# A change to a kernel

A Trainium2 kernel in raw Bass. Each change is traced through the code before it is run; then its result is given, and at the end why.

## The inputs

From the reference program:

~~~python
D_MODEL = 1024
BATCH = 1
SEQ = 256
DEPTH = 2
P_DIM = 256
NORM_EPS = 1e-6
MLA_HEADS = 8
MLA_Q_RANK = 384
MLA_KV_RANK = 256
MLA_NOPE = 64
MLA_ROPE = 32
MLA_V = 64
ROPE_THETA = 10000.0
Q_BLOCK = 128
DIL_CONFIGS = ((128, 1), (512, 4), (2048, 16))
DIL_GROUPS = len(DIL_CONFIGS)
DIL_HEADS_PER_GROUP = 8
DIL_HEADS = DIL_GROUPS * DIL_HEADS_PER_GROUP
DIL_HEAD_DIM = 64
DIL_WIDTH = DIL_HEADS * DIL_HEAD_DIM
D_FF = 3584
N_EXPERTS = 8
TOP_K = 2
D_EXPERT = 3584
N_DENSE_LAYERS = (DEPTH + 1) // 2
N_MOE_LAYERS = DEPTH // 2
IN_WIDTHS = (MLA_Q_RANK, MLA_KV_RANK, MLA_ROPE, DIL_WIDTH, DIL_WIDTH, DIL_WIDTH, D_MODEL, D_MODEL)
D_IN = sum(IN_WIDTHS)
kernel_name = "hybrid_mla_dilated_moe_ple"
_drawn_inputs = setup_inputs
def setup_inputs(seed: int = 0) -> dict:
    key = jax.random.key(seed)
    keys = jax.random.split(key, 32)
    counter = iter(range(32))
    nk = lambda: keys[next(counter)]
    w = lambda shape, fan_in: jax.random.normal(nk(), shape, jnp.float32) * (fan_in ** -0.5)
    gain = lambda shape: 1.0 + 0.05 * jax.random.normal(nk(), shape, jnp.float32)
    start = jax.random.randint(nk(), (BATCH, 1), 0, 1024, dtype=jnp.int32)
    positions = start + jnp.arange(SEQ, dtype=jnp.int32)[None, :]
    return {
        "x": jax.random.normal(nk(), (BATCH, SEQ, D_MODEL), jnp.float32),
        "p": jax.random.normal(nk(), (DEPTH, BATCH, SEQ, P_DIM), jnp.float32),
        "positions": positions,
        "attn_norm": gain((DEPTH, D_MODEL)),
        "w_in": w((DEPTH, D_MODEL, D_IN), D_MODEL),
        "q_norm": gain((DEPTH, MLA_Q_RANK)),
        "w_uq": w((DEPTH, MLA_Q_RANK, MLA_HEADS * (MLA_NOPE + MLA_ROPE)), MLA_Q_RANK),
        "kv_norm": gain((DEPTH, MLA_KV_RANK)),
        "w_ukv": w((DEPTH, MLA_KV_RANK, MLA_HEADS * (MLA_NOPE + MLA_V)), MLA_KV_RANK),
        "w_br_mla": w((DEPTH, MLA_HEADS * MLA_V, D_MODEL), MLA_HEADS * MLA_V),
        "w_br_dil": w((DEPTH, DIL_HEADS_PER_GROUP * DIL_HEAD_DIM, D_MODEL), DIL_HEADS_PER_GROUP * DIL_HEAD_DIM),
        "w_out": w((DEPTH, D_MODEL, D_MODEL), D_MODEL),
        "ffn_norm": gain((DEPTH, D_MODEL)),
        "dense_w_gate": w((N_DENSE_LAYERS, D_MODEL, D_FF), D_MODEL),
        "dense_w_up": w((N_DENSE_LAYERS, D_MODEL, D_FF), D_MODEL),
        "dense_w_down": w((N_DENSE_LAYERS, D_FF, D_MODEL), D_FF),
        "router_w": w((N_MOE_LAYERS, D_MODEL, N_EXPERTS), D_MODEL),
        "router_b": 0.01 * jax.random.normal(nk(), (N_MOE_LAYERS, N_EXPERTS), jnp.float32),
        "moe_w_gate": w((N_MOE_LAYERS, N_EXPERTS, D_MODEL, D_EXPERT), D_MODEL),
        "moe_w_up": w((N_MOE_LAYERS, N_EXPERTS, D_MODEL, D_EXPERT), D_MODEL),
        "moe_w_down": w((N_MOE_LAYERS, N_EXPERTS, D_EXPERT, D_MODEL), D_EXPERT),
        "ple_norm": gain((DEPTH, D_MODEL)),
        "ple_w_gate": w((DEPTH, D_MODEL, D_MODEL), D_MODEL),
        "ple_w_proj": w((DEPTH, P_DIM, D_MODEL), P_DIM),
        "final_norm": gain((D_MODEL,)),
    }
def setup_inputs(seed=0):
    import zlib
    import numpy as np
    out = dict(_drawn_inputs(seed))
    spreads = {}
    factors = {'q_norm': 4.904, 'kv_norm': 3.171, 'router_b': 22.25, 'ple_norm': 3.361}
    for name, (base, spread) in spreads.items():
        noise = np.random.default_rng([zlib.crc32(name.encode()), seed]).standard_normal(out[name].shape)
        drawn = base * np.exp(spread * noise) if base else spread * noise
        out[name] = __import__('jax').numpy.asarray(drawn.astype(out[name].dtype))
    for name, factor in factors.items():
        out[name] = (out[name] * factor).astype(out[name].dtype)
    return out
~~~

## The kernel

This version passes the check below. Parts that the changes do not touch are left out, as marked.

~~~python
from contextlib import ExitStack
import numpy as np
import concourse.bass as bass
from concourse import mybir
F32 = mybir.dt.float32
F32R = mybir.dt.float32r
I32 = mybir.dt.int32
U32 = mybir.dt.uint32
ALU = mybir.AluOpType
ACT = mybir.ActivationFunctionType
AX = mybir.AxisListType
P = 128
D = 1024
S = 256
T = S // P
KD = D // P
CH = 512
EPS = 1e-6
QR, KVR, ROPE, NOPE, VD, MH = 384, 256, 32, 64, 64, 8
HQK = NOPE + ROPE
LAT = QR + KVR
# ... lines 22 to 25 left out
NF = FF // CH
NE = 8
PD = 256
BIG = 1e30
SLAB, UNIT = 2048, 1024
RAW, RING = 6, 4
UPF = 12
UPE = UPF * NF
LW = 336
U_L, U_V, U_UQ, U_UKV, U_Q, U_K = 0, 8, 20, 24, 26, 38
U_G, U_B, U_O, U_FF = 50, 66, 74, 82
# ... lines 37 to 46 left out
RANK = 6
# ... lines 48 to 53 left out
NB = NB_M + len(DIL_BATCHES)
# ... lines 55 to 68 left out
def trunk_kernel(nc, x, p, positions, attn_norm, q_norm, kv_norm, ffn_norm, router_w, router_b, ple_norm,
                 final_norm, stream, out):
    ctx = ExitStack()
    with ctx:
# ... lines 73 to 77 left out
        def at(name, shape, dtype, offset):
            return nc.alloc_sbuf_tensor_at(name, shape, dtype=dtype, offset=offset)
# ... lines 80 to 91 left out
        lo = sb("lo", [P, RING, UNIT], F32R)
        xs = sb("xs", [P, T, D])
        hT_hi = sb("hT_hi", [P, KD, S], F32R)
        hT_lo = sb("hT_lo", [P, KD, S], F32R)
# ... lines 96 to 101 left out
        iota = sb("iota", [P, P])
        cmask = sb("cmask", [P, 256])
        dist = sb("dist", [P, DG, 256])
        upper = sb("upper", [P, P], F32R)
        ones = sb("ones", [P, P], F32R)
        cos = sb("cos", [P, T, 16])
        sin = sb("sin", [P, T, 16])
        ss = sb("ss", [P, 8])
# ... lines 110 to 142 left out
        hnat = at("hnat", [P, T, D], F32, Tr)
        junk = at("junk", [P, 4, CH], F32, Tr + 8192)
# ... lines 145 to 169 left out
        hn_hi = at("hn_hi", [P, T, D], F32R, Dr)
        hn_lo = at("hn_lo", [P, T, D], F32R, Dr + 8192)
# ... lines 172 to 184 left out
        sel = at("sel", [P, T, P], F32R, Dr + 40960)
        selT = at("selT", [P, S], F32R, Dr + 41984)
        rt0 = Dr + 43008
        rw = at("rw", [P, KD, NE], F32, rt0)
        rw_hl = at("rw_hl", [P, KD, 2, NE], F32R, rt0 + 256)
        rb = at("rb", [P, NE], F32, rt0 + 768)
        lg = at("lg", [P, T, NE], F32, rt0 + 800)
        mx8 = at("mx8", [P, T, 8], F32, rt0 + 864)
        ix8 = at("ix8", [P, T, 8], U32, rt0 + 928)
        ixf = at("ixf", [P, T, 8], F32, rt0 + 992)
        oh1 = at("oh1", [P, T, NE], F32, rt0 + 1056)
        oh2 = at("oh2", [P, T, NE], F32, rt0 + 1120)
        mask = at("mask", [P, T, NE], F32R, rt0 + 1184)
# ... lines 198 to 203 stand in the diff
        pairs = at("pairs", [2 * NE, NE], F32, rt0 + 3072)
        npass = at("npass", [1, 1], I32, rt0 + 1472)
        gtok = at("gtok", [P, T, 2], F32, rt0 + 1504)
        gcur = at("gcur", [P, 1], F32, rt0 + 1536)
        toki = at("toki", [P, T], I32, rt0 + 1568)
        dump = at("dump", [P, 1], F32, rt0 + 1600)
# ... lines 210 to 219 left out
        ps = ctx.enter_context(nc.psum_tensor("ps", [P, 8, CH], F32))
        def sem(name):
            return ctx.enter_context(nc.semaphore(name))
# ... lines 223 to 229 left out
        gain_in, glat_in, p_in, rw_in = sem("gain_in"), sem("glat_in"), sem("p_in"), sem("rw_in")
# ... lines 231 to 241 left out
        class Layer:
            def __init__(self, name, index):
                self.n1, self.nl, self.n2, self.n3 = (Norm(4 * index + k) for k in range(4))
                self.ev_act = sem(name + "ev_act")
                self.ev_vec = sem(name + "ev_vec")
# ... lines 247 to 273 left out
                self.pout = sem(name + "pout")
        layers = [Layer(f"l{i}", i) for i in range(2)]
        nfin = Norm(8)
        GAINS = [n for y in layers for n in (y.n1, y.n2, y.n3)] + [nfin]
        f_sigd, f_t1, f_actd, f_tr, f_hi, f_lo, f_xadd = (sem("ff_" + n) for n in
                                                          ("sig", "t1", "act", "tr", "hi", "lo", "xadd"))
        (r_w, r_log, r_v, r_sg, r_msk, r_rank, r_np, hn_h, hn_l) = (sem("r_" + n) for n in (
            "w", "log", "v", "sg", "msk", "rank", "np", "hnh", "hnl"))
        r_lgt, r_fold, r_tot, hnf_ok = sem("r_lgt"), sem("r_fold"), sem("r_tot"), sem("hnf_ok")
        (e_sigd, e_t1, e_actd, e_tr, e_hi, e_lo, e_sel, e_gath, e_hsh, e_hsl, e_st, e_stev, e_yhi, e_ylo,
# ... lines 284 to 289 stand in the diff
            "tok", "step", "meta", "found", "gate", "ht", "nh", "nl", "y"))
        out_done, fin_act, fin_vec = sem("out_done"), sem("fin_act"), sem("fin_vec")
        def tok_blocks(dst, n):
# ... lines 293 to 303 left out
        groups = [(h, t) for h in range(2) for t in range(T)]
# ... lines 305 to 309 left out
        def lat_groups(dst):
            ds, banks = [], []
# ... lines 312 to 319 left out
        def unit_views(u, src, dst):
            i = 1 if u >= LBASE[1] else 0
            off, h = u - LBASE[i], u % 2
            slab, slot = src[:, (u // 2) % RAW, :], dst[:, u % RING, :]
# ... lines 324 to 371 left out
        def _(g):
# ... lines 373 to 381 left out
            def link(ins):
                gl[0] += 1
                ins.then_inc(g_link, 1)
                g.wait_ge(g_link, gl[0])
# ... lines 386 to 492 left out
            for i in range(2):
# ... lines 494 to 510 left out
                for t in range(T):
                    link(g.tensor_copy(knat[:, t, :, NOPE:HQK], krope[:, t, :].unsqueeze(1).to_broadcast([P, MH, ROPE])))
                g.sem_inc(y.rope_k, 1)
                g.wait_ge(y.nl.hn, y.nl.g + 4)
                if i == 0:
                    g.dma_start(glat[:, 0:QR], q_norm[1].partition_broadcast(P)).then_inc(glat_in, 16)
                    g.dma_start(glat[:, QR:LAT], kv_norm[1].partition_broadcast(P)).then_inc(glat_in, 16)
# ... lines 518 to 523 stand in the diff
                    link(power(y.n2))
                    g.tensor_tensor(r2[:], rx[:, y.n2.k, :], rx[:, y.n2.k, :], ALU.mult).then_inc(y.n2.rs, 1)
                else:
                    power(y.n2).then_inc(y.n2.rs, 1)
                g.wait_ge(y.n2.hn, y.n2.g + 4)
# ... lines 529 to 531 left out
                g.wait_ge(y.n3.hn, y.n3.g + 4)
# ... lines 533 to 536 left out
        def _(a):
            cur = [0]
            def split_to(n, dyn=0, de=0, kinds=None):
                while cur[0] < n:
                    u = cur[0]
                    s = u // 2
                    if u == 0:
                        a.wait_ge(raw0_in, 16)
                    else:
                        a.wait_ge(raw_in[s % RAW], 16 * (s // RAW + 1) + de)
                    a.wait_ge(used, dyn + u + 1)
                    src, dst = unit_views(u, raw, hi)
                    a.activation(dst, src, ACT.Copy).then_inc(hi_done, 1)
                    cur[0] += 1
# ... lines 551 to 553 left out
            def square(n, h, sem=None, base=0):
                for j in (2 * h, 2 * h + 1):
# ... lines 556 to 560 left out
                    a.activation(junk[:, j, :], xs[:, t, CH * h:CH * h + CH], ACT.Square,
                                 accum_out=ss[:, j:j + 1]).then_inc(n.sq, 1)
# ... lines 563 to 566 left out
            def hT_round(n, h):
                dsts, banks = hT_groups(hT_hi)
                for j in (2 * h, 2 * h + 1):
                    a.wait_ge(n.tr, n.g + j + 1)
                    a.activation(dsts[j], banks[j], ACT.Copy).then_inc(n.hi, 1)
            def scale_ready(n):
                a.wait_ge(n.rs, n.k + 1)
            def col(n, t):
                return rx[:, n.k, t:t + 1]
            def done(u, dyn=0):
                a.wait_ge(used, dyn + u + 1 + US0)
            def attn(i, dyn=0, de=0):
                y, b = layers[i], LBASE[i]
                kw = dict(dyn=dyn, de=de)
# ... lines 581 to 589 left out
                for h, bank in ((1, 4), (0, 2)):
                    for t in range(T):
                        a.activation(lat[:, t, LW * h:LW * h + LW], ps[:, bank + t, 0:LW], ACT.Copy,
                                     scale=col(y.n1, t)).then_inc(y.ev_act, 1)
                a.wait_ge(y.ev_act, 4)
                square_lat(y.nl)
                for j in range(3):
# ... lines 597 to 601 left out
                    for t in range(T):
                        a.activation(vd[:, t, CH * j:CH * j + CH], ps[:, 2 * (j % 2) + t, :], ACT.Copy,
                                     scale=col(y.n1, t)).then_inc(y.ev_act, 1)
# ... lines 605 to 633 left out
                def exps(n):
# ... lines 635 to 639 left out
                    for h in range(nh):
                        v = pr[:, n % 2, h * w:h * w + w]
                        ins = a.activation(v, v, ACT.Exp, bias=nmax[:, n % 2, h:h + 1],
                                           accum_out=sums[:, n % 4, h:h + 1])
# ... lines 644 to 664 left out
                def gate_evac(j, func, sig):
                    done(b + U_G + 4 * j + 3)
                    for t in range(T):
                        a.activation(gates[:, j // 2, t, CH * (j % 2):CH * (j % 2) + CH], ps[:, GATE_BANKS[t], :], func,
                                     scale=col(y.n1, t)).then_inc(sig, 1)
# ... lines 670 to 715 left out
                his, banks = hT_groups(hT_hi)
                for h in range(2):
                    split_to(b + U_B + 10 + 2 * h, **kw)
                    for j in (2 * h, 2 * h + 1):
                        a.wait_ge(y.mtr, j + 1)
                        a.activation(his[j], banks[j], ACT.Copy).then_inc(y.mhi, 1)
                if i == 1:
# ... lines 723 to 735 stand in the diff
                a.activation(tok_blocks(peT_hi, 2), pe_blocks(i), ACT.Copy).then_inc(y.phi, 1)
            def ple_gate(i, c, dyn=0):
                y, b = layers[i], PLG0[i]
                done(b + 4 * c + 3, dyn)
                scale_ready(y.n3)
                for t in range(T):
                    a.activation(psg[:, t, CH * c:CH * c + CH], ps[:, 4 + 2 * c + t, :], ACT.Sigmoid,
                                 scale=col(y.n3, t)).then_inc(y.pev_act, 1)
            def proj_out(c):
                done(PROJ0[1] + c)
                for t in range(T):
                    a.activation(pp[c][:, t, :], ps[:, PROJ_BANKS[c][t], :], ACT.Copy).then_inc(layers[1].pout, 1)
            attn(0)
            b = FF0[0]
            def f_sigmoid(u, dyn, n):
                a.wait_ge(used, dyn + u + 1 + US0)
                a.activation(f_sig[:, 0, :], ps[:, 0, :], ACT.Sigmoid, scale=col(layers[0].n2, 0))
                a.activation(f_sig[:, 1, :], ps[:, 1, :], ACT.Sigmoid, scale=col(layers[0].n2, 1)).then_inc(f_sigd, 1)
            def f_round(n):
                a.wait_ge(f_tr, n)
                a.activation(tok_blocks(faT_hi, 4), pair_blocks(6), ACT.Copy).then_inc(f_hi, 1)
# ... lines 757 to 788 left out
            hT_round(n1, 0)
            split_to(g0 + 11)
            ple_gate(0, 1)
            square(n1, 1)
            split_to(g0 + 12)
# ... lines 794 to 811 stand in the diff
            with a.Fori(0, npv) as q:
                dq = q * (UPE * NE)
                rq = q * (16 * 7 * NE)
                def gather_round():
                    for h in range(2):
                        a.wait_ge(e_gath, q * 4 + (h + 1))
                        a.activation(hs_hi[:, 4 * h:4 * h + 4, :], ps[:, 6 + h, :].rearrange("p (k s) -> p k s", s=P),
                                     ACT.Copy).then_inc(e_hsh, 1)
                def rows_round(halves):
                    for h in range(2):
                        a.wait_ge(e_ht, halves + h + 1)
                        a.activation(hs_hi[:, 4 * h:4 * h + 4, :], ps[:, 6 + h, :].rearrange("p (k s) -> p k s", s=P),
                                     ACT.Copy).then_inc(e_nh, 1)
                def step(ub, dyn, dr, ch, sel_t=False, metas=None, kept=None, ysc=(), ex=None, halves=None):
                    cur[0] = ub
                    if 1 in ysc:
                        split_to(ub + 3, dyn, dr)
                        y_out(1, ub - 1, dyn, ex)
                    split_to(ub + 5, dyn, dr)
                    a.wait_ge(e_tr, ch)
                    a.activation(eaT_hi[:], ps[:, 6, :].rearrange("p (k s) -> p k s", s=P), ACT.Copy).then_inc(e_hi, 1)
                    split_to(ub + 7, dyn, dr)
                    a.wait_ge(e_actd, ch + 1)
                    done(ub + 3, dyn)
                    a.activation(e_sig[:], ps[:, 0, :], ACT.Sigmoid).then_inc(e_sigd, 1)
                    split_to(ub + 10, dyn, dr)
                    if sel_t:
                        a.wait_ge(e_st, q + 1)
                        a.activation(selT[:], ps[:, 7, 0:S], ACT.Copy).then_inc(e_stev, 1)
                    if metas is not None:
                        if kept is not None:
                            a.wait_ge(e_gate, kept)
                        a.wait_ge(e_meta, metas)
                        a.activation(found[:], ps[:, 7, 0:2], ACT.Copy).then_inc(e_found, 1)
                    if 0 in ysc:
                        y_out(0, ub + 5, dyn, ex)
                    split_to(ub + 12, dyn, dr)
                    if halves is not None:
                        rows_round(halves)
# ... lines 851 to 890 left out
            kw = dict(dyn=dyn, de=de)
# ... lines 892 to 908 left out
        def _(v):
            cur = [0]
            vl = [0]
            def link(ins):
                vl[0] += 1
                ins.then_inc(v_link, 1)
                v.wait_ge(v_link, vl[0])
            def split_to(n, dyn=0):
                while cur[0] < n:
                    u = cur[0]
                    v.wait_ge(hi_done, dyn + u + 1)
                    src, h = unit_views(u, raw, hi)
                    _, dst = unit_views(u, raw, lo)
                    v.tensor_tensor(dst, src, h, ALU.subtract).then_inc(lo_done, 1)
                    cur[0] += 1
            def done(u, dyn=0):
                v.wait_ge(used, dyn + u + 1 + US0)
# ... lines 926 to 936 left out
            def x_gain(n, j):
                h, t = groups[j][0], groups[j][1]
                c = slice(CH * h, CH * h + CH)
                v.tensor_tensor(hnat[:, t, c], xs[:, t, c], gain[:, c], ALU.mult).then_inc(n.hn, 1)
# ... lines 941 to 943 left out
            def mean_square(n):
                v.wait_ge(n.sq, n.g + 2)
                link(v.tensor_scalar(part[:], ss[:, 0:2], 1.0 / D, EPS, ALU.mult, ALU.add))
                v.wait_ge(n.sq, n.g + 4)
                v.scalar_tensor_tensor(out=ms[:, 0:2], in0=ss[:, 2:4], scalar=1.0 / D, in1=part[:],
                                       op0=ALU.mult, op1=ALU.add).then_inc(n.ms, 1)
            def col(n, t):
                return rx[:, n.k, t:t + 1]
            def rest_groups(his, los, hi_d, lo_d, banks, base=0):
                for j, (h, l, bank) in enumerate(zip(hi_d, lo_d, banks)):
                    v.wait_ge(his, base + j + 1)
                    v.tensor_tensor(l, bank, h, ALU.subtract).then_inc(los, 1)
            def hT_rest(n, h):
                his, (los, banks) = hT_groups(hT_hi)[0], hT_groups(hT_lo)
# ... lines 958 to 968 stand in the diff
            def distances():
                v.wait_ge(const_ok, 2)
# ... lines 971 to 997 left out
            def attn(i, dyn=0):
# ... lines 999 to 1129 left out
                def merge(c):
                    for t in range(T):
                        v.wait_ge(y.ev_vec, 4 + 2 * c + t + 1)
                        m = merged[:, t, CH * c:CH * c + CH]
                        v.tensor_tensor(m, m, gates[:, 1, t, CH * c:CH * c + CH], ALU.add).then_inc(y.madd, 1)
                def merged_rest(h):
                    his, (los, banks) = hT_groups(hT_hi)[0], hT_groups(hT_lo)
                    for j in (2 * h, 2 * h + 1):
                        v.wait_ge(y.mhi, j + 1)
                        v.tensor_tensor(los[j], banks[j], his[j], ALU.subtract).then_inc(y.mlo, 1)
# ... lines 1140 to 1150 left out
                merge(1)
                split_to(b + U_B + 12, dyn)
                merged_rest(1)
# ... lines 1154 to 1179 stand in the diff
                v.tensor_tensor(tok_blocks(peT_lo, 2), pe_blocks(i), tok_blocks(peT_hi, 2), ALU.subtract).then_inc(y.plo, 1)
            def ple_gate(i, c, n):
                y = layers[i]
                gain_ready(n)
                if i == 1:
                    v.wait_ge(y.pout, 2 * c + 2)
                for t in range(T):
# ... lines 1187 to 1190 left out
                    v.tensor_tensor(m, m, o, ALU.mult).then_inc(y.pev_vec, 1)
                    v.wait_ge(y.pev_vec, 2 * c + t + 1)
                    v.tensor_tensor(xm, xm, m, ALU.add).then_inc(y.padd, 1)
# ... lines 1194 to 1197 left out
            def f_gate():
                v.tensor_tensor(f_sig[:], f_sig[:], ps[:, 0:2, :], ALU.mult).then_inc(f_t1, 1)
# ... lines 1200 to 1267 left out
            hT_rest(n1, 0)
            split_to(g0 + 11)
            ple_gate(0, 1, n1)
            split_to(g0 + 12)
            hT_rest(n1, 1)
# ... lines 1273 to 1282 stand in the diff
                                             op0=ALU.mult, op1=ALU.add)
            link(ins)
            for t in range(T):
# ... lines 1286 to 1290 left out
            v.tensor_tensor(dv[:], mx8[:, :, 0], mx8[:, :, 1], ALU.subtract).then_inc(r_v, 1)
            link(v.tensor_copy(ixf[:, :, 0:2], ix8[:, :, 0:2]))
            for j, oh in enumerate((oh1, oh2)):
                ins = v.tensor_tensor(oh[:], iota[:, 0:NE].unsqueeze(1).to_broadcast([P, T, NE]),
# ... lines 1295 to 1300 stand in the diff
            link(ins)
            for t in range(T):
# ... lines 1303 to 1324 stand in the diff
            with v.Fori(0, npv) as q:
                dq = q * (UPE * NE)
                def gather_copy():
# ... lines 1328 to 1334 stand in the diff
                        v.tensor_tensor(hs_lo[:, 4 * h:4 * h + 4, :], ps[:, 6 + h, :].rearrange("p (k s) -> p k s", s=P),
                                        hs_hi[:, 4 * h:4 * h + 4, :], ALU.subtract).then_inc(e_nl, 1)
                def y_rest(c):
                    v.wait_ge(e_yhi, q * 2 + (c + 1))
                    v.scalar_tensor_tensor(out=y_lo[:, CH * c:CH * c + CH], in0=ps[:, 4 + c, :], scalar=gcur[:, 0:1],
                                           in1=y_hi[:, CH * c:CH * c + CH], op0=ALU.mult, op1=ALU.subtract).then_inc(e_ylo, 1)
                def gate_up(ch):
                    v.wait_ge(e_sigd, ch + 1)
                    v.tensor_tensor(e_sig[:], e_sig[:], ps[:, 0, :], ALU.mult).then_inc(e_t1, 1)
                def up(ch, u, dyn):
# ... lines 1345 to 1352 stand in the diff
                                    ALU.subtract).then_inc(e_lo, 1)
                    split_to(ub + 8, dyn)
                    gate_up(ch)
                    split_to(ub + 10, dyn)
                    if sel_next is not None:
                        v.wait_ge(e_meta, metas)
                        build(sel_next)
                    split_to(ub + 12, dyn)
                    up(ch, ub + 9, dyn)
                    if halves is not None:
                        rows_rest(halves)
                cur[0] = b
                split_to(b + 1, dq)
                gather_copy()
# ... lines 1367 to 1374 stand in the diff
                    for f in range(2, NF):
                        step(b + 20 + 12 * (f - 2), dyn, ch0 + f, sel_next=(e + 1) if f == 2 else None,
                             metas=q * NE + e + 1, halves=(q * (2 * NE - 2) + 2 * e) if f == NF - 1 else None)
                    step(b + 80, dyn, ch0 + NF)
                    step(b + 92, dyn, ch0 + NF + 1)
# ... lines 1380 to 1386 left out
                v.tensor_tensor(eaT_lo[:], ps[:, 6, :].rearrange("p (k s) -> p k s", s=P), eaT_hi[:],
                                ALU.subtract).then_inc(e_lo, 1)
                split_to(bl + 83, dq)
                v.wait_ge(e_st, q + 1)
                v.tensor_scalar(slot[:], slot[:], -float(P), None, ALU.add).then_inc(r_msk, 1)
                v.wait_ge(r_msk, q + 2)
# ... lines 1393 to 1411 left out
            v.sem_inc(n3.hn, 2)
# ... lines 1413 to 1427 left out
            for t in range(T):
                m = hnat[:, t, CH:D]
                v.tensor_scalar(m, m, col(nfin, t), None, ALU.mult).then_inc(fin_vec, 1)
        @block.tensor
# ... lines 1432 to 1438 stand in the diff
                wl = lo[:, u % RING, 0:nk * w].rearrange("p (k n) -> p k n", k=nk)
                for kk in range(nk):
                    for t, bank in enumerate(outs):
                        o = ps[:, bank, c0:c0 + w]
                        ah, al = tile(l_hi, k0 + kk, t), tile(l_lo, k0 + kk, t)
                        pe.matmul(o, ah, wh[:, kk, :], start=(first and kk == 0), stop=False)
# ... lines 1445 to 1450 stand in the diff
                        ins = pe.matmul(ps[:, bank, c0:c0 + w], tile(l_hi, k0 + kk, t), wl[:, kk, :],
                                        start=False, stop=(last and kk == nk - 1))
                ins.then_inc(used, 1)
            def wide_unit(u, dyn, l_hi, l_lo, w, k, outs, first, last):
# ... lines 1455 to 1475 left out
            def turn_tiles(src, trs, ready, base, which=(0, 1, 2, 3)):
                for j in which:
                    h, t = groups[j]
                    pe.wait_ge(ready, base + j + 1)
                    for k in range(4):
                        ins = pe.transpose(ps[:, 4 + j, P * k:P * k + P], src[:, t, CH * h + P * k:CH * h + P * k + P], ident[:])
                    ins.then_inc(trs, 1)
            def x_turn(n, h):
                turn_tiles(hnat, n.tr, n.hn, n.g, (2 * h, 2 * h + 1))
            def attn(i, dyn=0):
# ... lines 1486 to 1523 left out
                def turn_round(r, dst, rr):
                    if r >= 2:
                        pe.wait_ge(y.tevac, r if r > 6 else r - 1)
                    if dst == "qk":
                        evacuated(9 + rr)
                        src = [[chunk[:, rr % 2, t, P * k:P * k + P] for k in range(4)] for t in range(T)]
                    elif dst == "mq":
                        pe.wait_ge(y.rope_q, 1)
                        src = [[qnat[:, t, 4 * rr + k, :] for k in range(4)] for t in range(T)]
                    else:
                        evacuated(8)
                        pe.wait_ge(y.rope_k, 1)
                        src = [[knat[:, t, 4 * rr + k, :] for k in range(4)] for t in range(T)]
# ... lines 1537 to 1670 left out
                for n in range(NB_M, NB, 2):
# ... lines 1672 to 1676 left out
                    last = n + 2 == NB
# ... lines 1678 to 1696 left out
                pe.wait_ge(y.ev_vec, 2)
# ... lines 1698 to 1700 left out
                pe.wait_ge(y.ev_vec, 4)
                pe.wait_ge(y.mlo, 2)
                for h in range(4):
                    if h == 1:
                        turn_tiles(merged, y.mtr, y.madd, 0, (2, 3))
                    if h == 2:
                        pe.wait_ge(y.mlo, 4)
                    unit(b + U_O + h, dyn, hT_hi, hT_lo, (2, CH), 2 * h, (0, 1), 0, h == 0, h == 3)
                pe.wait_ge(y.ev_vec, 8)
# ... lines 1710 to 1717 stand in the diff
                pe.wait_ge(p_in, 16 * (i + 1))
                for t in range(T):
# ... lines 1720 to 1728 stand in the diff
            n2 = layers[0].n2
            pe.wait_ge(layers[0].ev_vec, 10)
            cols(b, 0, hT_hi, hT_lo, (0, 1), ready=(n2.lo, n2.g), turn_between=(1, n2, 1))
            ple_turn(0)
            pe.wait_ge(layers[0].ev_vec, 12)
# ... lines 1734 to 1768 left out
            cols(g0, 0, hT_hi, hT_lo, (4, 5), ready=(n3.lo, n3.g), turn_between=(1, n3, 1))
            cols(g0 + 4, 0, hT_hi, hT_lo, (6, 7), turn_between=(2, n1, 0))
            attn(1)
# ... lines 1772 to 1800 stand in the diff
            with pe.Fori(0, npv) as q:
# ... lines 1802 to 1812 stand in the diff
                            if k % 4 == 3:
                                ins.then_inc(e_gath, 1)
                def turn(ch):
                    pe.wait_ge(e_actd, ch + 1)
# ... lines 1817 to 1819 left out
                def down(u, dyn, c, first, last):
                    for m in range(2):
# ... lines 1822 to 1827 stand in the diff
                                        start=(t == 0), stop=(t == T - 1))
                    ins.then_inc(e_meta, 1)
# ... lines 1830 to 1835 left out
                def step(ub, dyn, ch, fd, free=None, sel_t=False, metas=None, rows=None, halves=None):
                    if halves is not None:
                        pe.wait_ge(e_nl, halves + 1)
                    pe.wait_ge(e_t1, ch + 1)
                    unit(ub, dyn, hs_hi, hs_lo, (2, CH), 0, (0,), 0, True, False)
                    unit(ub + 1, dyn, hs_hi, hs_lo, (2, CH), 2, (0,), 0, False, False)
                    turn(ch)
                    if halves is not None:
                        pe.wait_ge(e_nl, halves + 2)
                    unit(ub + 2, dyn, hs_hi, hs_lo, (2, CH), 4, (0,), 0, False, False)
                    unit(ub + 3, dyn, hs_hi, hs_lo, (2, CH), 6, (0,), 0, False, True)
                    pe.wait_ge(e_lo, ch)
                    if free is not None:
                        pe.wait_ge(free[0], free[1] + 1)
                    down(ub + 4, dyn, 0, fd == 0, fd == NF - 1)
                    if sel_t:
                        for t in range(T):
                            ins = pe.transpose(ps[:, 7, P * t:P * t + P], sel[:, t, :].bitcast(F32), ident[:])
                        ins.then_inc(e_st, 1)
                    if metas is not None:
                        slot_rows(metas)
                    for m in range(4):
                        unit(ub + 6 + m, dyn, hs_hi, hs_lo, (2, CH), 2 * m, (1,), 0, m == 0, m == 3)
                    if rows is not None:
                        rows_turn(rows)
                    if free is not None:
                        pe.wait_ge(free[0], free[1] + 2)
                    down(ub + 10, dyn, 1, fd == 0, fd == NF - 1)
                pe.wait_ge(e_xadd, q * 2 + 2)
                gather()
                ch = q * (NF * NE)
# ... lines 1867 to 1872 left out
                pe.wait_ge(e_actd, ch + 1)
# ... lines 1874 to 1876 left out
                with pe.Fori(0, NE - 1) as e:
                    dyn = e * UPE + dq
                    ch0 = q * (NF * NE) + e * NF
                    halves = q * (2 * NE - 2) + 2 * e
# ... lines 1881 to 1887 left out
                for f in range(2, NF):
                    step(bl + 20 + 12 * (f - 2), dq, q * (NF * NE) + (el * NF + f), f - 1, sel_t=(f == 2))
                chl = q * (NF * NE) + NE * NF
                turn(chl)
# ... lines 1892 to 1897 stand in the diff
                        o, st = ps[:, 2 + 4 * t + c, :], selT[:, P * t:P * t + P]
                        pe.matmul(o, st, y_hi[:, CH * c:CH * c + CH], start=True, stop=False)
                        ins = pe.matmul(o, st, y_lo[:, CH * c:CH * c + CH], start=False, stop=True)
# ... lines 1901 to 1909 left out
def weight_stream(w):
    stream = np.zeros((N_SLABS, P, SLAB), np.float32)
    at = [0]
# ... lines 1913 to 1920 left out
    def gemm_cols(m, c0, width=CH):
        for h in range(2):
            put(m[CH * h:CH * h + CH, c0:c0 + width])
    def attn(i):
# ... lines 1925 to 1927 left out
        c0 = LAT + ROPE
# ... lines 1929 to 1941 left out
        for first, second in zip(blocks[0::2], blocks[1::2]):
# ... lines 1943 to 1986 left out
~~~

## The check

Each version is built for the chip and then run in the instruction-level simulator with its race detector on. The run must end, and the outputs must be finite and agree with the reference within bounds. A version can fail by a data race, a semaphore race, a deadlock, NaN or inf, wrong values, a read of memory that it has not written, or a refusal by the build. The simulator fills memory that was never written with NaN and refuses most reads of bytes that still belong to an earlier tile. The race detector takes semaphore waits and drains, with what follows from them, as order. Queue order serves between TensorE's matmuls and transposes, except in the row-tile case below; on another engine it does not order a compute instruction's write after an earlier compute instruction's read, whatever the distance. It also counts as data races, when nothing orders them, two engines on one PSUM bank and 32-partition quadrant, reads included; two matmuls from different row tiles of one tiling mode into one bank and quadrant; and two Pool instructions in which different Q7 cores both read or both write the same 16 partitions, the cores being counted from each operand's start partition. A wait on an engine's compute instruction covers its earlier compute instructions. Most reads of SBUF or PSUM bytes last written under another tensor's name are refused, padding included.

## Change 1, to the kernel above

~~~diff
--- before.py
+++ after.py
@@ -198,6 +198,7 @@
         gts = at("gts", [P, T, NE], F32, rt0 + 1248)
         slot = at("slot", [P, T, NE], F32, rt0 + 1312)
         dv = at("dv", [P, T], F32, rt0 + 1376)
+        gT = at("gT", [P, KD], F32, rt0 + 1792)
         w12 = at("w12", [P, 2, T], F32, rt0 + 1408)
         tot = at("tot", [P, 1], F32, rt0 + 1440)
         lgT = at("lgT", [2 * NE, S], F32, rt0 + 2048)
@@ -284,6 +285,7 @@
          e_scat, e_xadd, e_hn) = (sem("e_" + n) for n in (
              "sig", "t1", "act", "tr", "hi", "lo", "sel", "gath", "hsh", "hsl", "st", "stev", "yhi", "ylo",
              "scat", "xadd", "hn"))
+        e_gtok = sem("e_gtok")
         hy_in, rows_in, rows_out, x_back, x_kept = (sem(n) for n in (
             "hy_in", "rows_in", "rows_out", "x_back", "x_kept"))
         e_tok, e_step, e_meta, e_found, e_gate, e_ht, e_nh, e_nl, e_y = (sem("e_" + n) for n in (
@@ -518,6 +520,7 @@
                 g.wait_ge(y.madd, 4)
                 if i == 1:
                     g.dma_start(rw[:], router_w[0].rearrange("(k p) e -> p k e", p=P)).then_inc(rw_in, 16)
+                    g.dma_start(gT[:], ffn_norm[1].rearrange("(k p) -> p k", p=P)).then_inc(rw_in, 16)
                     g.dma_start(rb[:], router_b[0].partition_broadcast(P)).then_inc(rw_in, 16)
                 g.dma_start(pnat[:], p[i, 0].rearrange("(t p) c -> p t c", p=P)).then_inc(p_in, 16)
                 if i == 0:
@@ -723,13 +726,26 @@
                     split_to(b + U_O + 7, **kw)
                     ple_turn_hi(1)
                 split_to(b + U_O + 8, **kw)
+                if i == 1:
+                    for t in range(T):
+                        square_added(y, t)
+                    hT_round(y.n2, 0)
+                    split_to(b + U_FF + 2, **kw)
+                    square_added(y, 2)
+                    hT_round(y.n2, 1)
+                    square_added(y, 3)
+                    return
                 square(y.n2, 0)
-                if i == 0:
-                    split_to(b + U_FF + 2)
+                split_to(b + U_FF + 2)
                 hT_round(y.n2, 0)
-                split_to(b + U_FF + (3 if i == 0 else 2), **kw)
+                split_to(b + U_FF + 3, **kw)
                 square(y.n2, 1)
                 hT_round(y.n2, 1)
+            def square_added(y, j):
+                h, t = groups[j]
+                a.wait_ge(y.ev_vec, 8 + j + 1)
+                a.activation(junk[:, j, :], xs[:, t, CH * h:CH * h + CH], ACT.Square,
+                             accum_out=ss[:, j:j + 1]).then_inc(y.n2.sq, 1)
             def ple_turn_hi(i):
                 y = layers[i]
                 a.wait_ge(y.ptr2, 1)
@@ -794,18 +810,19 @@
             hT_round(n1, 1)
             attn(1)
             n2 = layers[1].n2
-            scale_ready(n2)
-            a.activation(hn_hi[:, 0, :], hnat[:, 0, :], ACT.Copy, scale=col(n2, 0)).then_inc(hn_h, 1)
             a.wait_ge(r_log, 1)
             a.activation(lgT[:], ps[0:2 * NE, 0, 0:S], ACT.Copy).then_inc(r_lgt, 1)
-            a.activation(hn_hi[:, 1, :], hnat[:, 1, :], ACT.Copy, scale=col(n2, 1)).then_inc(hn_h, 1)
+            scale_ready(n2)
+            a.wait_ge(n2.hn, n2.g + 4)
+            for t in range(T):
+                a.activation(hn_hi[:, t, :], hnat[:, t, :], ACT.Copy, scale=col(n2, t)).then_inc(hn_h, 1)
             proj_out(0)
             a.wait_ge(r_v, 1)
             a.activation(w12[:, 0, :], dv[:], ACT.Sigmoid).then_inc(r_sg, 1)
             a.activation(w12[:, 1, :], dv[:], ACT.Sigmoid, scale=-1.0).then_inc(r_sg, 1)
-            proj_out(1)
             for t in range(T):
                 a.activation(hnf[:, t, :], hnat[:, t, :], ACT.Copy, scale=col(n2, t)).then_inc(hnf_ok, 1)
+            proj_out(1)
             a.wait_ge(r_np, 1)
             npv = a.value_load(npass[0:1, 0:1], min_val=1, max_val=2)
             b = FF0[1]
@@ -958,11 +975,13 @@
                 for j in (2 * h, 2 * h + 1):
                     v.wait_ge(n.hi, n.g + j + 1)
                     v.tensor_tensor(los[j], banks[j], his[j], ALU.subtract).then_inc(n.lo, 1)
-            def add_and_gain(i, n, c, banks):
-                y = layers[i]
+            def add_out(y, c, banks):
                 for t in range(T):
                     m = xs[:, t, CH * c:CH * c + CH]
                     v.tensor_tensor(m, m, ps[:, banks + t, :], ALU.add).then_inc(y.ev_vec, 1)
+            def add_and_gain(i, n, c, banks):
+                y = layers[i]
+                add_out(y, c, banks)
                 for t in range(T):
                     v.wait_ge(y.ev_vec, 8 + 2 * c + t + 1)
                     x_gain(n, 2 * c + t)
@@ -1154,26 +1173,38 @@
                 split_to(b + U_O + 6, dyn)
                 done(b + U_O + 3)
                 gain_ready(y.n2)
-                add_and_gain(i, y.n2, 0, 0)
                 if i == 1:
-                    v.wait_ge(rw_in, 32)
+                    add_out(y, 0, 0)
+                    v.wait_ge(rw_in, 48)
                     v.tensor_tensor(pairs[:], ident[0:2 * NE, 0:NE], ident[0:2 * NE, NE:2 * NE], ALU.add)
+                    link(v.tensor_tensor(rw[:], rw[:], gT[:].unsqueeze(2).to_broadcast([P, KD, NE]), ALU.mult))
                     link(v.tensor_copy(rw_hl[:, :, 0, :], rw[:]))
                     v.tensor_tensor(rw_hl[:, :, 1, :], rw[:], rw_hl[:, :, 0, :], ALU.subtract).then_inc(r_w, 1)
                     split_to(b + U_O + 7, dyn)
                     ple_turn_lo(1)
+                    split_to(b + U_O + 8, dyn)
+                    hT_rest(y.n2, 0)
+                    for t in range(T):
+                        v.wait_ge(y.ev_vec, 8 + t + 1)
+                        x_gain(y.n2, t)
+                    split_to(b + U_FF + 2, dyn)
+                    done(b + U_O + 7)
+                    add_out(y, 1, 2)
+                    hT_rest(y.n2, 1)
+                    mean_square(y.n2)
+                    for t in range(T):
+                        v.wait_ge(y.ev_vec, 10 + t + 1)
+                        x_gain(y.n2, 2 + t)
+                    return
+                add_and_gain(i, y.n2, 0, 0)
                 split_to(b + U_O + 8, dyn)
-                if i == 0:
-                    split_to(b + U_FF + 2)
+                split_to(b + U_FF + 2)
                 hT_rest(y.n2, 0)
-                split_to(b + U_FF + (3 if i == 0 else 2), dyn)
+                split_to(b + U_FF + 3, dyn)
                 done(b + U_O + 7)
                 add_and_gain(i, y.n2, 1, 2)
-                if i == 1:
-                    mean_square(y.n2)
                 hT_rest(y.n2, 1)
-                if i == 0:
-                    mean_square(y.n2)
+                mean_square(y.n2)
             def ple_turn_lo(i):
                 y = layers[i]
                 v.wait_ge(y.phi, 1)
@@ -1273,10 +1304,12 @@
             mean_square(n1)
             attn(1)
             n2 = layers[1].n2
+            def row_rest(t, h):
+                v.wait_ge(hn_h, t + 1)
+                c = slice(CH * h, CH * h + CH)
+                v.scalar_tensor_tensor(out=hn_lo[:, t, c], in0=hnat[:, t, c], scalar=col(n2, t), in1=hn_hi[:, t, c],
+                                       op0=ALU.mult, op1=ALU.subtract).then_inc(hn_l, 1)
             v.wait_ge(n2.rs, n2.k + 1)
-            v.wait_ge(hn_h, 1)
-            v.scalar_tensor_tensor(out=hn_lo[:, 0, :], in0=hnat[:, 0, :], scalar=col(n2, 0), in1=hn_hi[:, 0, :],
-                                   op0=ALU.mult, op1=ALU.subtract).then_inc(hn_l, 1)
             v.wait_ge(r_fold, 1)
             for t in range(T):
                 ins = v.scalar_tensor_tensor(out=lg[:, t, :], in0=ps[:, 1, NE * t:NE * t + NE], scalar=col(n2, t), in1=rb[:],
@@ -1295,6 +1328,25 @@
                                       ixf[:, :, j:j + 1].to_broadcast([P, T, NE]), ALU.is_equal)
             link(ins)
             v.tensor_tensor(mask[:], oh1[:], oh2[:], ALU.add).then_inc(r_msk, 1)
+            row_rest(0, 0)
+            v.wait_ge(r_tot, 1)
+            link(v.tensor_reduce(tot[:], ps[:, 0, 0:NE], AX.X, ALU.max))
+            v.tensor_scalar(npass[:], tot[0:1, :], float(P), 1.0, ALU.is_gt, ALU.add).then_inc(r_np, 1)
+            v.wait_ge(r_rank, 1)
+            link(v.scalar_tensor_tensor(out=slot[:], in0=ps[:, RANK, 0:2 * NE].rearrange("p (t e) -> p t e", e=NE),
+                                        scalar=1.0, in1=mask[:], op0=ALU.add, op1=ALU.mult))
+            link(v.tensor_scalar(slot[:], slot[:], -1.0, None, ALU.add))
+            def select(e):
+                for t in range(T):
+                    ins = v.tensor_scalar(sel[:, t, :], iota[:], slot[:, t, bass.ds(e, 1)], None, ALU.is_equal)
+                ins.then_inc(e_sel, 1)
+            def build(e):
+                v.tensor_copy(gtok[:, :, 0:1], gts[:, :, bass.ds(e, 1)]).then_inc(e_gtok, 1)
+                select(e)
+            select(0)
+            row_rest(1, 0)
+            row_rest(0, 1)
+            row_rest(1, 1)
             v.wait_ge(r_sg, 2)
             for t in range(T):
                 ins = v.tensor_scalar(gts[:, t, :], oh1[:, t, :], w12[:, 0, t:t + 1], None, ALU.mult)
@@ -1303,22 +1355,7 @@
                 ins = v.scalar_tensor_tensor(out=gts[:, t, :], in0=oh2[:, t, :], scalar=w12[:, 1, t:t + 1],
                                              in1=gts[:, t, :], op0=ALU.mult, op1=ALU.add)
             link(ins)
-            v.wait_ge(r_tot, 1)
-            link(v.tensor_reduce(tot[:], ps[:, 0, 0:NE], AX.X, ALU.max))
-            v.tensor_scalar(npass[:], tot[0:1, :], float(P), 1.0, ALU.is_gt, ALU.add).then_inc(r_np, 1)
-            v.wait_ge(r_rank, 1)
-            link(v.scalar_tensor_tensor(out=slot[:], in0=ps[:, RANK, 0:2 * NE].rearrange("p (t e) -> p t e", e=NE),
-                                        scalar=1.0, in1=mask[:], op0=ALU.add, op1=ALU.mult))
-            link(v.tensor_scalar(slot[:], slot[:], -1.0, None, ALU.add))
-            def build(e):
-                v.tensor_copy(gtok[:, :, 0:1], gts[:, :, bass.ds(e, 1)])
-                for t in range(T):
-                    ins = v.tensor_scalar(sel[:, t, :], iota[:], slot[:, t, bass.ds(e, 1)], None, ALU.is_equal)
-                ins.then_inc(e_sel, 1)
-            build(0)
-            v.wait_ge(hn_h, 2)
-            v.scalar_tensor_tensor(out=hn_lo[:, 1, :], in0=hnat[:, 1, :], scalar=col(n2, 1), in1=hn_hi[:, 1, :],
-                                   op0=ALU.mult, op1=ALU.subtract).then_inc(hn_l, 1)
+            v.tensor_copy(gtok[:, :, 0:1], gts[:, :, 0:1]).then_inc(e_gtok, 1)
             v.wait_ge(r_np, 1)
             npv = v.value_load(npass[0:1, 0:1], min_val=1, max_val=2)
             b = FF0[1]
@@ -1328,7 +1365,7 @@
                     for h in range(2):
                         v.wait_ge(e_gath, q * 4 + (h + 3))
                         v.tensor_copy(hs_lo[:, 4 * h:4 * h + 4, :],
-                                      ps[:, 2 + h, :].rearrange("p (k s) -> p k s", s=P)).then_inc(e_hsl, 1)
+                                      ps[:, 4 + h, :].rearrange("p (k s) -> p k s", s=P)).then_inc(e_hsl, 1)
                 def rows_rest(halves):
                     for h in range(2):
                         v.wait_ge(e_nh, halves + h + 1)
@@ -1345,8 +1382,8 @@
                     done(u, dyn)
                     v.wait_ge(e_t1, ch + 2)
                     v.tensor_tensor(e_act[:], e_sig[:], ps[:, 1, :], ALU.mult).then_inc(e_actd, 1)
-                def step(ub, dyn, ch, sel_next=None, metas=None, halves=None):
-                    cur[0] = ub
+                def step(ub, dyn, ch, sel_next=None, metas=None, halves=None, begun=0):
+                    cur[0] = ub + begun
                     split_to(ub + 5, dyn)
                     v.wait_ge(e_hi, ch)
                     v.tensor_tensor(eaT_lo[:], ps[:, 6, :].rearrange("p (k s) -> p k s", s=P), eaT_hi[:],
@@ -1367,8 +1404,9 @@
                 split_to(b + 8, dq)
                 ch = q * (NF * NE)
                 gate_up(ch)
+                split_to(b + 9, dq)
                 up(ch, b + 7, dq)
-                step(b + 8, dq, ch + 1)
+                step(b + 8, dq, ch + 1, begun=1)
                 with v.Fori(0, NE - 1) as e:
                     dyn = e * UPE + dq
                     ch0 = q * (NF * NE) + e * NF
@@ -1432,7 +1470,7 @@
         def _(pe):
             def token_block(src, k, t):
                 return src[:, k, P * t:P * t + P]
-            def unit(u, dyn, l_hi, l_lo, dims, k0, outs, c0, first, last, tile=token_block, beside=None):
+            def unit(u, dyn, l_hi, l_lo, dims, k0, outs, c0, first, last, tile=token_block, beside=None, before_lo=None):
                 nk, w = dims
                 pe.wait_ge(hi_done, dyn + u + 1)
                 wh = hi[:, u % RING, 0:nk * w].rearrange("p (k n) -> p k n", k=nk)
@@ -1445,6 +1483,8 @@
                         pe.matmul(o, al, wh[:, kk, :], start=False, stop=False)
                     if beside and kk == 0:
                         beside()
+                if before_lo:
+                    before_lo()
                 pe.wait_ge(lo_done, dyn + u + 1 + LO0)
                 for kk in range(nk):
                     for t, bank in enumerate(outs):
@@ -1710,8 +1750,10 @@
                 for h in range(4):
                     if i == 1 and h == 1:
                         ple_turn(1)
-                    if h == 2:
+                    if h == 2 and i == 0:
                         x_turn(y.n2, 0)
+                    if h == 2 and i == 1:
+                        turn_tiles(xs, y.n2.tr, y.ev_vec, 8, (0, 1))
                     unit(b + U_O + 4 + h, dyn, hT_hi, hT_lo, (2, CH), 2 * h, (2, 3), 0, h == 0, h == 3)
             def ple_turn(i):
                 y = layers[i]
@@ -1720,9 +1762,9 @@
                     for k in range(2):
                         ins = pe.transpose(ps[:, 4 + 2 * i, PD * t + P * k:PD * t + P * k + P], pnat[:, t, P * k:P * k + P], ident[:])
                 ins.then_inc(y.ptr2, 1)
-            def ple_proj(i, c, beside=None):
+            def ple_proj(i, c, beside=None, before_lo=None):
                 unit(PROJ0[i] + c, 0, peT_hi, peT_lo, (2, CH), 0, PROJ_BANKS[c] if i == 1 else (2 - 2 * c, 3 - 2 * c),
-                     0, True, True, beside=beside)
+                     0, True, True, beside=beside, before_lo=before_lo)
             pe.wait_ge(const_ok, 1)
             attn(0)
             b = FF0[0]
@@ -1772,29 +1814,31 @@
             n2 = layers[1].n2
             pe.wait_ge(layers[1].plo, 1)
             pe.wait_ge(n2.lo, n2.g + 2)
-            ple_proj(1, 0)
-            x_turn(n2, 1)
-            pe.wait_ge(r_w, 1)
-            pe.wait_ge(layers[1].ev_vec, 10)
-            for h in range(2):
-                pe.wait_ge(n2.lo, n2.g + 2 * h + 2)
-                for k in range(4 * h, 4 * h + 4):
-                    pe.matmul(ps[0:2 * NE, 0, 0:S], rw_hl[:, k, :, :].rearrange("p s e -> p (s e)"), hT_hi[:, k, :],
-                              start=(k == 0), stop=False)
-                    ins = pe.matmul(ps[0:NE, 0, 0:S], rw_hl[:, k, 0, :], hT_lo[:, k, :], start=False, stop=(k == KD - 1))
-            ins.then_inc(r_log, 1)
+            def turn_and_logits():
+                turn_tiles(xs, n2.tr, layers[1].ev_vec, 8, (2, 3))
+                pe.wait_ge(r_w, 1)
+                for h in range(2):
+                    pe.wait_ge(n2.lo, n2.g + 2 * h + 2)
+                    for k in range(4 * h, 4 * h + 4):
+                        pe.matmul(ps[0:2 * NE, 0, 0:S], rw_hl[:, k, :, :].rearrange("p s e -> p (s e)"), hT_hi[:, k, :],
+                                  start=(k == 0), stop=False)
+                        ins = pe.matmul(ps[0:NE, 0, 0:S], rw_hl[:, k, 0, :], hT_lo[:, k, :], start=False, stop=(k == KD - 1))
+                ins.then_inc(r_log, 1)
             def fold():
                 pe.wait_ge(r_lgt, 1)
                 for t in range(T):
                     ins = pe.matmul(ps[:, 1, NE * t:NE * t + NE], lgT[:, P * t:P * t + P], pairs[:], start=True, stop=True)
                 ins.then_inc(r_fold, 1)
+            def ranks():
+                pe.wait_ge(r_msk, 1)
+                pe.matmul(ps[:, 0, 0:NE], ones[:], mask[:, 0, :], start=True, stop=False)
+                pe.matmul(ps[:, 0, 0:NE], ones[:], mask[:, 1, :], start=False, stop=True).then_inc(r_tot, 1)
+                pe.matmul(ps[:, RANK, 0:2 * NE], upper[:], mask[:].rearrange("p t e -> p (t e)"), start=True, stop=False)
+                pe.matmul(ps[:, RANK, NE:2 * NE], ones[:], mask[:, 0, :], start=False, stop=True).then_inc(r_rank, 1)
+            pe.wait_ge(layers[1].ev_vec, 10)
+            ple_proj(1, 0, turn_and_logits, fold)
             pe.wait_ge(layers[1].ev_vec, 12)
-            ple_proj(1, 1, fold)
-            pe.wait_ge(r_msk, 1)
-            pe.matmul(ps[:, 0, 0:NE], ones[:], mask[:, 0, :], start=True, stop=False)
-            pe.matmul(ps[:, 0, 0:NE], ones[:], mask[:, 1, :], start=False, stop=True).then_inc(r_tot, 1)
-            pe.matmul(ps[:, RANK, 0:2 * NE], upper[:], mask[:].rearrange("p t e -> p (t e)"), start=True, stop=False)
-            pe.matmul(ps[:, RANK, NE:2 * NE], ones[:], mask[:, 0, :], start=False, stop=True).then_inc(r_rank, 1)
+            ple_proj(1, 1, ranks)
             pe.wait_ge(r_np, 1)
             npv = pe.value_load(npass[0:1, 0:1], min_val=1, max_val=2)
             b = FF0[1]
@@ -1802,11 +1846,12 @@
                 dq = q * (UPE * NE)
                 def gather():
                     pe.wait_ge(e_sel, q * NE + 1)
-                    for src, banks in ((hn_hi, (6, 7)), (hn_lo, (2, 3))):
+                    for src, banks in ((hn_hi, (6, 7)), (hn_lo, (4, 5))):
                         if src is hn_lo:
-                            pe.wait_ge(hn_l, 2)
-                            pe.wait_ge(layers[1].pout, 4)
+                            pe.wait_ge(layers[1].pout, 2)
                         for k in range(KD):
+                            if src is hn_lo and k % 4 == 0:
+                                pe.wait_ge(hn_l, 2 + k // 2)
                             for t in range(T):
                                 ins = pe.matmul(ps[:, banks[k // 4], P * (k % 4):P * (k % 4) + P],
                                                 src[:, t, P * k:P * k + P], sel[:, t, :], start=(t == 0), stop=(t == T - 1))
@@ -1822,6 +1867,7 @@
                         unit(u + m, dyn, eaT_hi, eaT_lo, (2, CH), 2 * m, (4 + c,), 0, first and m == 0, last and m == 1)
                 def slot_rows(n):
                     pe.wait_ge(e_tok, 1)
+                    pe.wait_ge(e_gtok, n)
                     pe.wait_ge(e_sel, n)
                     for t in range(T):
                         ins = pe.matmul(ps[:, 7, 0:2], sel[:, t, :].bitcast(F32), gtok[:, t, :],
@@ -1892,6 +1938,7 @@
                 pe.wait_ge(e_lo, chl)
                 down(bl + 80, dq, 0, False, True)
                 down(bl + 82, dq, 1, False, True)
+                pe.wait_ge(layers[1].pout, 4)
                 for c in range(2):
                     pe.wait_ge(e_ylo, q * 2 + (3 + c))
                     for t in range(T):
~~~

### Trace

1. Hunks in order.
 - `gT` [P, 8] F32 is added at rt0+1792, 32 bytes. Semaphore `e_gtok` is added.
 - Pool: a third DMA on `rw_in`, loading `gT`.
 - ACT, layer 1: `square_added` waits on `ev_vec` instead of going through `square`. After attention, the `lgT` evacuation moves ahead of both `hn_hi` activations, and `hnf` moves ahead of `proj_out(1)`.
 - DVE: `add_out` is split out, `rw` is multiplied by `gT`, and the order in layer 1 is new. `row_rest` works in halves, `select(0)` moves ahead of the `r_sg` wait, and `gather_copy` reads banks 4 and 5. `step` gains `begun`.
 - PE: transposes read `xs`, `before_lo` is added, and logits, fold and ranks are nested in the two projection units. `hn_lo` is gathered into banks 4 and 5, and a `pout` wait of 4 moves to the end of a pass.

2. `gT` placement. Bytes rt0+1792..1823 lie after `dump` (1600..1603) and before `lgT` (2048). Lines 210 to 219 are left out, and the printed neighbours do not overlap. The DMA writes element k*128+p to `gT[p,k]`, the layout of `rw[p,k,e]`. Three DMAs add 16 each, and `v.wait_ge(rw_in, 48)` can only be met by all three. The multiply is linked before `rw_hl` reads `rw`. The last source dim is strided, which the Trainium skill's DMA page prices at one descriptor per element (1024 here) and does not forbid. Closed as far as the lines show.

3. Does the router still see the gain? Logits are now xs · (gain · rw), scaled by `col(n2, t)` when `lg` is formed. The algebra is unchanged, and `hnat` still carries the gain for the experts. Values agree.

4. Transposes of `xs`. `turn_tiles(xs, y.n2.tr, y.ev_vec, 8, (0, 1))` waits for 9 and 10, the two increments of `add_out(y, 0, 0)`. Tiles 2 and 3 wait for 11 and 12, from `add_out(y, 1, 2)`. Could `hT_round(n2, 0)` overwrite `hT_hi` while units U_O+6 and U_O+7 read it? The first half holds k 0..3, read by units U_O+4 and U_O+5, which PE issued before the transposes; the TensorE page states that matmuls complete in program order. The second half is rewritten only after transposes issued behind unit U_O+7. Closed.

5. Squares and statistics. `square_added` runs j = 0, 1, 2, 3 in that order, so `sq` at g+2 means `ss[:, 0:2]` and g+4 means the rest. `mean_square` follows `hT_rest(y.n2, 1)`, whose `hi` waits ACT meets before square 3; square 3 needs only `ev_vec` 12, already given. No cycle.

6. Deadlock through the nested units. With U_FF = 82 taken as the first projection unit, ACT splits 82 and 83 needing units 78 and 79 done; PE reaches both. DVE splits both, waits for unit 81, and adds. PE inside unit 82 waits for `ev_vec` 11 and 12, `r_w`, and `lo` at g+4. Then `fold` waits for `r_lgt`, which ACT gives after `r_log` with no need of unit 82. Unit 83 calls `ranks`, which waits for `r_msk` from DVE; DVE needs `r_fold` and `n2.rs`. It drains.

7. Accumulation across the nesting. Unit 82 has an open group while transposes write banks 6 and 7 and logits write bank 0. The PSUM page limits a `first_mm` clear to its own bank. `PROJ_BANKS` is left out; the new gather waits, `pout` 2 before banks 4 and 5 and `pout` 4 before banks 2 and 3, fit ((4,5),(2,3)). Bank 0 is free after `ev_vec` 10, and again after `r_lgt`. Bank 6 was emptied by `plo`, then by `hT_rest`, before RANK. Nothing collides on that reading.

8. `hn_l` counts. DVE issues `row_rest(0, 0)`, `(1, 0)`, `(0, 1)`, `(1, 1)`. The gather waits `2 + k // 2` at k = 0, which is 2 (both first halves), and at k = 4, which is 4 (both second halves). Correct.

9. Does the gather still have `hn_hi` complete when it starts? Before the change, `build(0)` followed `v.wait_ge(r_sg, 2)`. ACT gave `r_sg` after both `hn_hi` activations, so `e_sel` at 1 carried both to PE. Now `select(0)` stands ahead of that wait. DVE's waits up to it are `n2.rs`, `r_fold`, `hn_h` ≥ 1 (inside `row_rest(0, 0)`, t + 1 = 1), `r_tot` and `r_rank`. The wait for `hn_h` 2 sits in `row_rest(1, 0)`, after `select(0)`.

10. Other routes from ACT's `hn_hi[:, 1, :]` write to PE. ACT issues `lgT` (`r_lgt`), `hn_hi` t=0 (`hn_h` 1), `hn_hi` t=1 (`hn_h` 2), then `proj_out(0)` (`pout` 1, 2). PE waits for `r_lgt`, which precedes both; `r_msk` and `r_np`, which DVE gives without `hn_h` 2; and `e_sel` 1, as step 9. The splits for units 82 and 83 came earlier still. `layers[1].pout` is waited for only under `if src is hn_lo`, and `hn_hi` is first in the tuple.

11. The gather call is preceded by `pe.wait_ge(e_xadd, q * 2 + 2)`. At q = 0 this needs two increments given before the loop. Their origin is left out, but neither ACT nor DVE gives `e_xadd` in the printed stretch from `attn(1)` to the loop, so nothing shown makes it follow `hn_h` 2. At q = 0, k = 0, t = 1, the matmul reads `hn_hi[:, 1, 0:128]` with no order after ACT's write.

12. Remaining places. `e_gtok` gets 1 from the initial copy and one per `build`, and `slot_rows(n)` waits for n, in step with `e_sel`. `begun=1` starts the step at b+9, where `split_to(b + 9)` left `cur`. `hnf` now precedes completion of unit 83, and its address is left out, so possible aliasing stays unsettled. Banks 4 and 5 are copied to `hs_lo` before `down` reuses them, assuming the first step waits for `e_hsl` in lines left out.

13. Weighing. Counts, values and progress hold. The fault met first is the read of `hn_hi[:, 1, :]` by the first gather against ACT's second activation: the carrier was `r_sg`, ahead of `e_sel` and of `r_np`, and it has moved behind both. A detector that orders by semaphores should report it whatever the timing; only the unseen source of `e_xadd` could cover it. The forecast is a data race.

Verdict before the run: it fails with a data race (chance of passing: 17 in 100).

### Result

The version failed with a data race.

~~~text
RaceCondition: Single-core race (core 0)
READ(hn_hi_124) without proper synchronization with prior op WRITE(hn_hi_124) which is Activation instruction #600, but this READ is only synchronized with Activation instructions through #599.
Prior Instruction I-2384 : ACT Activation out=[dt.float32r@hn_hi_124_set+1024:[[2048, 128], [1, 1024]]] in=[dt.float32@hnat_96_set+1024:[[2048, 128], [1, 1024]], 0, dt.float32@rx_70_set+13:[[18, 128], [1, 1]], 0] func=ActivationFunctionType.Copy  update:S[r_hnh]++1
Current Instruction I-10344 :  PE Matmult out=[dt.float32@ps_set+3072:[[4096, 128], [1, 128]]] in=[dt.float32r@sel_137_set+128:[[256, 128], [1, 128]], dt.float32r@hn_hi_124_set+1024:[[2048, 128], [1, 128]]] start_tensor_calc=False stop_tensor_calc=True tile_size=(128, 128) tile_position=(0, 0) 
~~~

## Trying a fix

Steps 9 to 11 found this. PE matmul I-10344 reads `hn_hi_124` from element 1024, the t = 1 row that Activation instruction #600 (I-2384, `r_hnh`) writes, while PE is ordered only through #599. The gather needs its own wait for `hn_h` 2; `select(0)` can stay early.

~~~diff
--- before.py
+++ after.py
@@ -1847,4 +1847,5 @@
                 def gather():
                     pe.wait_ge(e_sel, q * NE + 1)
+                    pe.wait_ge(hn_h, 2)
                     for src, banks in ((hn_hi, (6, 7)), (hn_lo, (4, 5))):
                         if src is hn_lo:
~~~

ACT raises `hn_h` exactly twice, once per row, and nothing printed lowers it, so a wait for 2 covers both writes in every pass. ACT reaches the second increment without needing the gather, so no cycle arises. The main risk is a fault hidden behind this one: `hnf` now precedes the wait for the second projection unit, and its address is left out. The printed counts of `hn_l`, `pout` and `e_gtok` hold, so a pass is likely. Chance of passing: 82 in 100.

The patched version passed the check.

The run confirms that the missing order was the only fault the check met; the patched version was not run on a chip. The patch cures it: both `hn_hi` rows are complete before the gather reads either. It gives up one overlap, that of the `k = 0`, `t = 0` matmul with ACT's second activation, and keeps the early `select(0)`. In a second pass the wait is already met. No other printed place needs the same wait.

## Why change 1 failed

The deciding rule is the check's: semaphore waits, with what follows from them, make order, and a wait on an engine's compute instruction covers its earlier compute instructions. Before the change, `build(0)` followed `v.wait_ge(r_sg, 2)`, and ACT issues both `r_sg` sigmoids after both `hn_hi` activations, so `e_sel` carried both rows to PE.

The Trainium skill's page "Trainium Architecture — The Big Picture" says engines run independently and unsynced access to the same memory is a real hazard, so a chip could gather stale rows; whether its timing would do so is not run.

The trace in hindsight. The forecast was right for the right cause. Steps 9 to 11 decided it: the moved `select(0)`, the `hn_h` wait of 1, and the exact matmul. Step 10 says `layers[1].pout` is waited for only under `if src is hn_lo`, but `pe.wait_ge(layers[1].pout, 4)` also stands at the end of a pass, as step 1 says; that is too late to order the first gather, so the forecast is unaffected. Step 7 counts this wait of 4 among the new gather waits, which is false: inside `gather` the only `pout` wait is for 2.

Step 11's doubt about the source of `e_xadd` is settled: it did not order the write. Step 12's doubt about `hnf` aliasing is settled for the check only, since the patched version keeps that order and passes. Step 7 rested on unprinted `PROJ_BANKS`, step 6 on the unprinted `US0` and `PROJ0`, and step 12 on unseen waits before `down`; the passing run is consistent with all three. No second fault was asserted, and none showed.

To carry over. When a producer's signal is moved ahead of a wait on its engine, list every other engine's accesses that the signal carried through that wait, and check that each consumer that depends on them is still ordered after them, by its own wait or through another signal.
